# A change to a kernel

A Trainium2 kernel in raw Bass for eight cores. Each change is traced through the code before it is run; then its result is given, and at the end why.

## The inputs

From the reference program:

~~~python
D_MODEL = 2048
BATCH = 1
SEQ = 512
DEPTH = 1
MEM_LEN = 256
N_HEADS_A = 8
N_KV_A = 2
HEAD_DIM_A = 128
ATTN_WIDTH = N_HEADS_A * HEAD_DIM_A
KV_WIDTH = N_KV_A * HEAD_DIM_A
IDX_HEADS = 16
IDX_DIM = 64
TOPK_MAX = 256
BLOCK_Q = 128
REL_BUCKETS = 32
REL_MAX_DIST = 128
SSM_WIDTH = D_MODEL // 4
SSM_GROUP = 16
SSM_GROUPS = SSM_WIDTH // SSM_GROUP
SSM_STATE = 64
X_HEADS = 4
X_HEAD_DIM = 128
X_WIDTH = X_HEADS * X_HEAD_DIM
D_FF = (11 * D_MODEL) // 4
CONV_WIDTH = 3
EPS = 1e-6
IN_SPLITS = (ATTN_WIDTH, KV_WIDTH, KV_WIDTH, IDX_HEADS * IDX_DIM, IDX_DIM, IDX_HEADS, SSM_WIDTH, D_MODEL, D_MODEL)
IN_COLS = sum(IN_SPLITS)
kernel_name = "hybrid_dsa_s5_gated_block"
~~~

The reference program's inputs, by name, type and shape, before any split over the cores:

~~~text
x: float32 [1, 512, 2048]
mem: float32 [1, 256, 2048]
rel_bias: float32 [32, 8]
norm_mix: float32 [1, 2048]
w_in: float32 [1, 2048, 7248]
ssm_lambda_re: float32 [1, 32, 64]
ssm_lambda_im: float32 [1, 32, 64]
ssm_log_dt: float32 [1, 32]
ssm_b_re: float32 [1, 32, 64, 16]
ssm_b_im: float32 [1, 32, 64, 16]
ssm_c_re: float32 [1, 32, 16, 64]
ssm_c_im: float32 [1, 32, 16, 64]
ssm_d: float32 [1, 32, 16]
ssm_w_glu: float32 [1, 512, 512]
ssm_b_glu: float32 [1, 512]
w_branch_a: float32 [1, 1024, 2048]
w_branch_b: float32 [1, 512, 2048]
w_out: float32 [1, 2048, 2048]
norm_cross: float32 [1, 2048]
norm_mem: float32 [1, 2048]
w_cross_q: float32 [1, 2048, 512]
w_cross_kv: float32 [1, 2048, 1024]
w_cross_o: float32 [1, 512, 2048]
norm_ffn: float32 [1, 2048]
w_up: float32 [1, 2048, 11264]
ffn_conv_w: float32 [1, 3, 11264]
ffn_conv_b: float32 [1, 11264]
w_down: float32 [1, 5632, 2048]
norm_final: float32 [2048]
~~~

## The kernel

This version passes the check below. Parts that the changes do not touch are left out, as marked.

~~~python
from contextlib import ExitStack
import numpy as np
import concourse.bass as bass
from concourse import mybir
F32 = mybir.dt.float32
F32R = mybir.dt.float32r
ALU = mybir.AluOpType
ACT = mybir.ActivationFunctionType
AX_X = mybir.AxisListType.X
CORES = 8
P = 128
D = 2048
T = 512
KD = D // P
M = 256
MT = M // P
HEADS, KVH, DH = 8, 2, 128
# ... lines 18 to 21 left out
SB = SSM // P
GROUPS, GC, GP = 32, 16, 64
ST = GROUPS * GP // P
XH = 4
DFF = 11 * D // 4
FB = DFF // P
# ... lines 28 to 32 left out
OWN = T // CORES
HALO = 2
WIN = OWN + HALO
FIRST = T - WIN
G = 4
S = 32
SETS = 3
START = [HALO, HALO + S, 0]
LATEST = max(START)
HALF_P = P // 2
PER_BANK = 6
PARTS = [range(j * PER_BANK, min((j + 1) * PER_BANK, KD)) for j in range(3)]
# ... lines 45 to 58 left out
WIDE = 2048
SPLIT = WIDE // 2
RING = 7
QUARTER = KD // 4
INPUTS_AT = 3
UP_PASSES = DFF // (2 * T)
HALF = DFF - UP_PASSES * 2 * T
ENTRIES = 2 * FB
PARAMS = [("g_mix", KD), ("lam_re", ST), ("lam_im", ST), ("log_dt", ST), ("ident", P), ("same_token", P),
          ("g_cross", KD), ("g_mem", KD), ("g_ffn", KD), ("b_glu", SB), ("d_skip", SB), ("halo_on", 1),
          ("pick", G * G), ("conv_b", ENTRIES), ("conv_w", 3 * ENTRIES), ("causal", T)]
PCOL, NPARAM = {}, 0
for _name, _n in PARAMS:
# ... lines 72 to 84 stand in the diff
for _u, (_name, _n) in enumerate(STREAM):
    UNITS.setdefault(_name, []).append(_u)
    SIZES.append(_n)
    OFFSETS.append(_at)
    _at += _n * P
AT = {n: us[0] for n, us in UNITS.items()}
END = {n: us[-1] + 1 for n, us in UNITS.items()}
S5_SLOTS, LATE_SLOTS, MEM_SLOTS = 5, 3, 2
X_SLOT = RING
FIRST_S5 = X_SLOT + 1
# ... lines 95 to 122 stand in the diff
    with ctx:
        def sb(name, shape, dtype=F32):
            return ctx.enter_context(nc.sbuf_tensor(name, [P] + list(shape), dtype))
        def sb_parts(name, shape):
            with nc.sbuf_tensor(name, [P] + list(shape), F32) as plain:
                pass
            return plain, sb(name + "_parts", shape, F32R)
        ring, ring_parts = sb_parts("ring", [RING, WIDE])
# ... lines 131 to 135 left out
        def carve(area, *shapes):
            at, views = 0, []
# ... lines 138 to 143 left out
        late, late_parts = sb_parts("late", [KD * T])
# ... lines 145 to 149 left out
        s_in = sb("s_in", [SB, P])
# ... lines 151 to 161 left out
        bb_re, bb_im, cc, bbt, pw, pw_t, cs, bu, spin, s5t, lo, vsum, hi, xs = carve(s5_area, *shapes)
        ends = sb("ends", [2, SB, PRE])
        state = sb("state", [2, 4, SB])
        y_in = sb("y_in", [SB, WIN])
        y = sb("y", [SB, WIN])
        gel = sb("gel", [SB, WIN])
# ... lines 168 to 170 left out
        sig_b, sig_a = (a.rearrange("p s c -> p (s c)")[:, 0:KD * WIN].rearrange("p (k t) -> p k t", k=KD) for a in (rows, rows_x))
# ... lines 172 to 179 left out
        oc_rows, oc_t, squares = carve(rest, [SETS * P], [SETS * P], [T])
        mem_raw, mem_parts = (a[:, 0:mem_places].rearrange("p (b n k m) -> p b n k m", b=3, n=2, k=QUARTER)
                              for a in (x_area, x_area_parts))
        kct = x_area[:, MEM_SLOTS * WIDE:MEM_SLOTS * WIDE + XH * M].rearrange("p (h m) -> p h m", h=XH)
# ... lines 184 to 186 left out
        bias = vt[:, :, :].rearrange("p t c -> p (t c)").rearrange("p (j c) -> p j c", j=KVH)
        values = rows[:, 0:KVH, :].rearrange("p j t -> p (j t)")
        chain = [bu[:, :, :, :].rearrange("p n j t -> p (n j t)"), vsum[:, :, :, :, :].rearrange("p n j m c -> p (n j m c)")]
        s_last = score[:, :]
        res = s_rows
# ... lines 192 to 195 left out
        mem_norm = sb("mem_norm", [M + MT])
# ... lines 197 to 201 left out
        act_z = acc[:, :, :].rearrange("p s (k t) -> p s k t", k=KD)
        act_x = rows_x.rearrange("p s (k t) -> p s k t", k=KD)
# ... lines 204 to 206 left out
        hidden, newest = carve(x_area[:, MEM_SLOTS * WIDE:], [FB, OWN], [2 * T])
        taps = [relu[:, :, :].rearrange("p a c -> p (a c)"), window[:, :, :].rearrange("p k t -> p (k t)"), newest]
        gate = kit
        padded, = carve(rest, [16, WIN])
        gfin = norm[:, 0:T]
        bank = [ctx.enter_context(nc.psum_tensor(f"bank{i}", [P, T], F32)) for i in range(8)]
        left, right = bank[0:3], bank[3:6]
        s_bank = bank[0:4]
# ... lines 215 to 222 stand in the diff
                sems[name] = ctx.enter_context(nc.semaphore(name))
            return sems[name]
        def col(name, i=0, rows_=slice(0, P)):
            a = PCOL[name][0] + i
            return par[rows_, a:a + 1]
# ... lines 228 to 235 left out
        def query_moves(heads, src):
            own = src[:, :, HALO:WIN].rearrange("p h (s t) -> p h s t", t=S)
            return ((qt[:, 0:2, heads, :].rearrange("p s h t -> p h s t"), own), (qt[:, 2, heads, :], src[:, :, 0:S]))
        def part(a, j):
            return a[:, PARTS[j].start:PARTS[j].stop, :]
        def memory_keys(h):
# ... lines 242 to 255 stand in the diff
            if s < sets - 1:
                eng.wait_ge(sem(f"{name}_set"), s + 1)
            else:
                used(eng, name)
        def high(u, n=SPLIT):
            return ring_parts[:, SLOT[u], SPLIT:SPLIT + n]
        def low(u, n=SPLIT):
            return ring_parts[:, SLOT[u], 0:n]
        block = ctx.enter_context(nc.Block())
        @block.tensor
        def _(pe):
# ... lines 267 to 279 stand in the diff
                pe.wait_ge(sem("w_lo"), SPLITS.index(u) + 1)
                return high(u), low(u)
            def three(out_, l, r, start, stop):
# ... lines 283 to 293 stand in the diff
                        for g in range(G):
                            at = (k % per * G + g) * width
                            ins = mm(banks[n][S * g:S * (g + 1), 0:width], lhs(s, k), w[:, at:at + width],
                                     k == 0, k == tiles - 1)
                        if k == tiles - 1 and s != sets[-1]:
                            ins.then_inc(sem(f"{name}_set"), 1)
                    if k % per == per - 1:
                        ins.then_inc(sem("units_done"), 1)
# ... lines 302 to 308 left out
            def feature_unit(name, k, rhs, banks, ready=lambda j: None):
                units = len(UNITS[name])
                w = need(UNITS[name][k])
                for j, blocks in enumerate(PARTS):
                    if k == 0:
                        ready(j)
                    for b in blocks:
                        at = (b - blocks.start) * WIN
# ... lines 317 to 322 left out
                ins.then_inc(sem("units_done"), 1)
# ... lines 324 to 333 left out
            def s5_turn(q):
                def job():
                    pe.wait_ge(sem("powers_ready"), q + 1)
                    for n in range(2):
                        turn(f"powers{q}{n}", pw[:, n, :, :].rearrange("p j t -> p (j t)"), SB)
                return job
            def s5_past(q):
                def job():
                    pe.wait_ge(sem("s_kept"), QT)
                    for n in range(2):
                        copied(pe, f"powers{q}{n}")
                        b = fill(f"past{q}{n}")
                        for j in range(SB):
                            at = j * P + q * 2 * GC
                            ins = mm(b[:, j * PRE * 2 * GC:(j + 1) * PRE * 2 * GC], pw_t[:, n, j, :],
                                     s_rows[:, :, at:at + 2 * GC], True, True)
                        ended(ins, f"past{q}{n}")
                return job
            def s5_drive(q):
                def job():
                    copied(pe, "s_in")
                    r = slice(2 * GC * q, 2 * GC * (q + 1))
                    for n in range(2):
                        copied(pe, ("b_re", "b_im")[n])
                        b = fill(f"drive{q}{n}")
                        for j in range(SB):
# ... lines 360 to 365 stand in the diff
                    b = fill(f"y{q}")
                    r = slice(2 * GC * q, 2 * GC * (q + 1))
                    for j in range(SB):
                        for n in range(2):
                            ins = mm(b[r, j * WIN:(j + 1) * WIN], cc[:, n, j * SB + q, :], xs[:, n, j, :], n == 0, n == 1)
                    ended(ins, f"y{q}")
                return job
            def dots(s, r):
                def job():
                    for j in range(len(PARTS)):
                        pe.wait_ge(sem(f"q_kept{j}"), QUERY_MOVES[j])
                    pe.wait_ge(sem("index_keys"), 16)
                    b = fill(f"dots{s}{r}")
                    for g in range(G):
                        ins = mm(b[S * g:S * (g + 1), :], qi[:, r * G + g, START[s]:START[s] + S], kit[:, :], True, True)
                    ended(ins, f"dots{s}{r}")
# ... lines 382 to 388 left out
            def spread_mask(s):
                def job():
                    pe.wait_ge(sem("mask_done"), 1)
                    b = fill(f"mask{s}")
                    r = slice(S * s, S * (s + 1))
                    ended(mm(b[:, :], same_token[r, :], mask[r, :], True, True), f"mask{s}")
                return job
            TILES = [(kv, s) for s in range(SETS) for kv in range(KVH)]
            def logits(n):
                def job():
                    kv, s = TILES[n]
                    b = fill(f"logits{n}")
                    ended(mm(b[:, :], qt[:, s, kv * G:(kv + 1) * G, :].rearrange("p h t -> p (h t)"), kt[:, kv, :], True, True), f"logits{n}")
                return job
            def turn_prob(n):
                def job():
                    kv, s = TILES[n]
                    pe.wait_ge(sem("exp_done"), n + 1)
                    turn(f"prob{n}", biasm[:, kv * SETS + s, :], QT)
                return job
            def weigh(n):
                def job():
                    kv, s = TILES[n]
                    copied(pe, f"prob{n}")
                    b = fill(f"attn{n}")
                    for j in range(QT):
                        ins = mm(b[:, 0:P], prob_t[:, n % 2, j * P:(j + 1) * P], vt[:, j, kv * P:(kv + 1) * P],
                                 j == 0, j == QT - 1)
                    ended(ins, f"attn{n}")
                return job
            def mem_norms():
                pe.wait_ge(sem("mem_sq_read"), 4)
                b = fill("mem_norm")
                mm(b[:, 0:M], ones[:, :], mem_sum, True, True)
                for t in range(MT):
                    ins = mm(b[:, M + t:M + t + 1], mem_sum[:, t * P:(t + 1) * P], ones[:, 0:1], True, True)
                ended(ins, "mem_norm")
# ... lines 426 to 434 left out
                ins.then_inc(sem("units_done"), 1)
# ... lines 436 to 445 left out
                ins.then_inc(sem("units_done"), 1)
# ... lines 447 to 461 left out
            for u in range(KD // 2):
# ... lines 463 to 469 left out
                ins.then_inc(sem("units_done"), 1)
# ... lines 471 to 504 left out
            for k in range(KD):
# ... lines 506 to 508 left out
                for job in ga_jobs.get(k, ()):
                    job()
            def gb_ready(j):
                if j == 0:
                    pe.wait_ge(sem("q_kept2"), QUERY_MOVES[2])
# ... lines 514 to 529 stand in the diff
                    if k == 0 and h % 2 == 0:
# ... lines 531 to 565 stand in the diff
                    turn(f"{name}{s}", src[:, s, :], 4)
                def ready(s):
                    if s == 0:
                        turn_set(0)
                        turn_set(1)
                    if s == 1:
                        turn_set(2)
# ... lines 573 to 584 stand in the diff
                if s % 2 == 0:
                    b = fill(f"cross_logits{s // 2}")
                for h in range(XH):
                    at = s * P + h * S
# ... lines 589 to 600 left out
            for s in range(SETS):
                for t in range(MT):
                    for h in range(XH):
                        at = t * P + h * S
                        ins = mm(b[S * h:S * (h + 1), s * P:(s + 1) * P], xprob_t[:, s, at:at + S],
# ... lines 606 to 612 stand in the diff
                    for s in range(SETS):
                        pe.wait_ge(sem(f"up_rows{s}"), p - 1)
                if p == 0:
                    pe.wait_ge(sem("cq_rows"), SETS)
# ... lines 617 to 623 stand in the diff
                pe.wait_ge(sem(f"up_rows{s}"), UP_PASSES)
# ... lines 625 to 631 stand in the diff
        def _(sp):
            def load(u):
                n = SIZES[u]
                src = bass.AP(tensor=wstream.tensor, offset=OFFSETS[u], ap=[[n, P], [1, n]])
                sp.dma_start(slots[SLOT[u]][:, 0:n], src).then_inc(sem(f"raw{SLOT[u]}"), 16)
            for k in range(KD):
                sp.dma_start(xg[:, k, :], xt[:, k, :]).then_inc(sem(f"x_in{k}"), 16)
                if k % 2 == 0 and k // 2 < RING:
                    load(k // 2)
                if k == INPUTS_AT:
                    sp.dma_start(par[:, EARLY:], params[:, EARLY:]).then_inc(sem("params_in"), 16)
            for u in LOADS:
                if BEFORE[u] is not None:
                    sp.wait_ge(sem("units_done"), BEFORE[u] + 1)
                elif SLOT[u] == X_SLOT:
                    used(sp, "values")
                elif SLOT[u] == FIRST_S5:
                    sp.wait_ge(sem("gelu_done"), 1)
                elif SLOT[u] == FIRST_LATE:
                    sp.wait_ge(sem("heads_turned"), KVH * SETS)
# ... lines 652 to 658 stand in the diff
                sp.dma_start(out[:, s, :], rows[:, s, :]).then_inc(sem("out_stored"), 16)
            sp.wait_ge(sem("out_stored"), 32)
        @block.vector
        def _(dve):
# ... lines 663 to 667 left out
            def mult(out_, a, b):
                return nc.vector.tensor_tensor(out_, a, b, ALU.mult)
# ... lines 670 to 676 left out
            def inverse_root(y_, v, t, done, count):
# ... lines 678 to 684 left out
                dve.wait_ge(sem(done), count)
# ... lines 686 to 690 left out
            def split_low(u):
                n = SIZES[u]
                dve.wait_ge(sem("w_hi"), SPLITS.index(u) + 1)
                nc.vector.tensor_tensor(low(u, n), slots[SLOT[u]][:, 0:n], high(u, n).bitcast(F32), ALU.subtract).then_inc(
                    sem("w_lo"), 1)
# ... lines 696 to 786 left out
            read(nc.vector.tensor_copy(s_in[:, :, :], b[:, :].rearrange("p (j t) -> p j t", j=SB)), "s_in")
# ... lines 788 to 830 left out
            def scan(q):
                dve.wait_ge(sem("past_done"), q + 1)
                for j in range(SB):
                    mag = s5p[:, 18, SB * j + q:SB * j + q + 1].to_broadcast([P, P])
                    for n, (z, w) in enumerate(((s1, re), (s2, im))):
                        go(nc.vector.tensor_tensor_scan(z[:, j, :], mag, w[:, j, :], state[:, q % 2, n, j:j + 1], ALU.mult, ALU.add))
                gone()
# ... lines 838 to 851 left out
            def keep_y(q):
                b = filled(dve, f"y{q}")
                r = slice(2 * GC * q, 2 * GC * (q + 1))
                dve.wait_ge(sem("skip_ready"), 1)
                read(plus(y[r, :, :], b[r, 0:SB * WIN].rearrange("p (j t) -> p j t", j=SB), y_in[r, :, :]), f"y{q}")
# ... lines 857 to 949 left out
            for s in range(SETS):
# ... lines 951 to 955 left out
                plus(biasm[:, s, 0:T - d], bias[:, 0, d:], b[:, 0:T - d]).then_inc(sem("masked"), 1)
                read(plus(biasm[:, SETS + s, 0:T - d], bias[:, 1, d:], b[:, 0:T - d]), f"mask{s}")
            TILES = [(kv, s) for s in range(SETS) for kv in range(KVH)]
            def shift(n):
# ... lines 960 to 970 left out
            def normalise(n):
                dve.wait_ge(sem("exp_done"), n + 1)
                step(nc.vector.reciprocal(small[:, 40 + n:41 + n], small[:, 32 + n:33 + n]))
                kv, s = TILES[n]
                b = filled(dve, f"attn{n}")
                read(nc.vector.tensor_scalar(head_out[:, n % 2, :], b[:, 0:P], small[:, 40 + n:41 + n], None, ALU.mult), f"attn{n}")
                copied(dve, f"attn{n}")
                blocks(ya[:, kv * G:(kv + 1) * G, START[s]:START[s] + S],
                       head_out[:, n % 2, :].rearrange("p (b t) -> p b t", t=S)).then_inc(sem("heads_turned"), 1)
                dve.wait_ge(sem("heads_turned"), n + 1)
            def mem_norms():
                b = filled(dve, "mem_norm")
                v, t = mem_chain[:, 0, :], mem_chain[:, 1, :]
                read(nc.vector.tensor_scalar(v, b[:, 0:M + MT], 1.0 / D, EPS, ALU.mult, ALU.add), "mem_norm")
                copied(dve, "mem_norm")
                inverse_root(mem_norm[:, :], v, t, "mem_norm_ready", 1)
            def gelu(part):
# ... lines 988 to 994 left out
                else:
                    dve.wait_ge(sem("gelu_mid"), 1)
                    mult(gel[:, :, :], y[:, :, :], gel[:, :, :]).then_inc(sem("gelu_done"), 1)
# ... lines 998 to 1044 stand in the diff
                read(mult(dst[:, s, :, :].rearrange("p (g i) t -> p i g t", g=G), b, by), f"{name}{s}")
# ... lines 1046 to 1056 stand in the diff
                v, t = small[:, 80:83], small[:, 84:87]
                b = filled(dve, name)
                read(nc.vector.tensor_scalar(v, b[:, 0:SETS], 1.0 / D, EPS, ALU.mult, ALU.add), name)
# ... lines 1060 to 1066 stand in the diff
                sem("cq_rows"), 1)
            dve.wait_ge(sem("cq_rows"), SETS)
            blocks(cq_t, cq_rows).then_inc(sem("cq_turned"), 1)
# ... lines 1070 to 1082 left out
            for s in range(SETS):
                ins = nc.vector.tensor_scalar(oc_rows[:, s * P:(s + 1) * P], b[:, s * P:(s + 1) * P], small[:, 60 + s:61 + s], None,
                                              ALU.mult)
                if s == SETS - 1:
                    read(ins, "cross_out")
                else:
# ... lines 1089 to 1095 stand in the diff
                n = 4 if p < UP_PASSES else 2
                w = n * P
                e = 16 * p
                banks = (left, right)[p % 2]
                dve.wait_ge(sem("up_set"), 2 * p + 2)
                nc.vector.tensor_scalar(rows[:, 1, 0:w], banks[1][:, 0:w], small[:, 93:94], None, ALU.mult).then_inc(
# ... lines 1102 to 1105 left out
                for s in (2, 0, 1):
                    dve.wait_ge(sem(f"up_rows{s}"), p + 1)
                    blocks(padded[:, 0:f, START[s]:START[s] + S], rows[:, s, 0:w].rearrange("p (f t) -> p f t", t=S)).then_inc(
# ... lines 1109 to 1132 left out
        def _(act):
# ... lines 1134 to 1140 left out
            def split_high(u):
                n = SIZES[u]
                act.wait_ge(sem(f"raw{SLOT[u]}"), 16 * USE[u])
                copy(high(u, n), slots[SLOT[u]][:, 0:n]).then_inc(sem("w_hi"), 1)
# ... lines 1145 to 1153 left out
            def s5_inputs():
                for dst, src in ((b_raw[:, 0, :], b_re), (b_raw[:, 1, :], b_im),
                                 (cc[:, 0, :, :].rearrange("p j c -> p (j c)"), c_re),
                                 (cc[:, 1, :, :].rearrange("p j c -> p (j c)"), c_im), (rel_sb, rel), (onehot_sb, onehot)):
                    act.dma_start(dst, src).then_inc(sem("s5_in"), 16)
# ... lines 1159 to 1184 left out
            def s5_drive(q):
                for n in range(2):
                    b = filled(act, f"drive{q}{n}")
                    if q:
                        act.wait_ge(sem("states_ready"), q)
                    read(copy(bu[:, n, :, :], b[:, :].rearrange("p (j t) -> p j t", j=SB)), f"drive{q}{n}")
# ... lines 1191 to 1221 left out
            for dst, src in query_moves(slice(0, PER_BANK), features_of(q_bank, 0)):
                copy(dst, src).then_inc(sem("q_kept0"), 1)
            set_used(act, "q", 2)
            f = features_of(q_bank, 2)
            for h in range(2):
                r = slice(h * ID, (h + 1) * ID)
                copy(qi[r, HEADS + h:IH:2, :], f[r, :, :]).then_inc(sem("q_kept2"), 1)
# ... lines 1229 to 1242 left out
            for i in range(3):
                act.dma_start(mem_raw[:, i, 1, :, :], memt[:, QUARTER * i:QUARTER * (i + 1), :]).then_inc(sem(f"mem_in{i}"), 16)
            for j in range(len(PARTS)):
                set_used(act, "ga", j)
                nc.scalar.activation(part(sig_a, j), features_of(ga_bank, j), ACT.Sigmoid).then_inc(sem("gate_a_done"), 1)
            def mem_square(i):
                act.wait_ge(sem(f"mem_in{i}"), 16)
                if i:
                    act.wait_ge(sem("mem_sq_read"), i)
                else:
                    act.wait_ge(sem("weighed"), SETS * G)
                nc.scalar.activation(mem_sq[:, :, :].rearrange("p a b -> p (a b)"),
                                     mem_raw[:, i % 3, 1, :, :].rearrange("p k m -> p (k m)"), ACT.Square).then_inc(
                    sem("mem_sq_done"), 1)
            def mem_high(i):
                for k in range(QUARTER):
                    ins = copy(mem_parts[:, i % 3, 0, k, :], mem_raw[:, i % 3, 1, k, :], col("g_mem", QUARTER * i + k))
                ins.then_inc(sem("mem_hi_done"), 1)
# ... lines 1261 to 1266 left out
            def exp(n):
                kv, s = TILES[n]
                tile = biasm[:, kv * SETS + s, :]
                act.wait_ge(sem("shifted"), n + 1)
                nc.scalar.activation(tile, tile, ACT.Exp, bias=small[:, 24 + n:25 + n],
                                     accum_out=small[:, 32 + n:33 + n]).then_inc(sem("exp_done"), 1)
            def keep_prob(n):
                b = filled(act, f"prob{n}")
                if n >= 2:
                    filled(act, f"attn{n - 2}")
                read(copy(prob_t[:, n % 2, :], b[:, :]), f"prob{n}")
            def gelu(_):
# ... lines 1279 to 1322 stand in the diff
                    if first + s:
                        act.wait_ge(sem("row_squares"), first + s)
                    nc.scalar.activation(squares, res[:, s, :], ACT.Square, accum_out=small[:, 64 + s:65 + s]).then_inc(
# ... lines 1326 to 1329 left out
            for s in (0, 2):
                set_used(act, "cq", s)
                copy(cq_rows[:, s * P:(s + 1) * P], left[s][:, 0:P], small[:, 88 + s:89 + s]).then_inc(sem("cq_rows"), 1)
            for s in range(SETS):
                b = filled(act, f"cross_logits{s // 2}")
                act.wait_ge(sem("cross_max"), s // 2 + 1)
                ins = nc.scalar.activation(xprob[:, s, :], b[:, s % 2 * M:(s % 2 + 1) * M], ACT.Exp, scale=QS,
                                           bias=small[:, 52 + s:53 + s], accum_out=small[:, 56 + s:57 + s])
# ... lines 1338 to 1347 left out
            for p in range(UP_PASSES + 1):
# ... lines 1349 to 1351 left out
                banks = (left, right)[p % 2]
                for s in (0, 2):
                    if s == 0:
                        act.wait_ge(sem("up_set"), 2 * p + 1)
                    else:
                        act.wait_ge(sem("units_done"), AT["up"] + (KD * (p + 1) if p < UP_PASSES else KD * p + KD // 2))
                    if p:
                        act.wait_ge(sem("up_turned"), SETS * p)
                    copy(rows[:, s, 0:w], banks[s][:, 0:w], small[:, 92 + s:93 + s]).then_inc(sem(f"up_rows{s}"), 1)
# ... lines 1361 to 1534 left out
        first, n = 2 * T * p, (2 * T if p < UP_PASSES else HALF) // G
# ... lines 1536 to 1548 left out
    q, k, v, qi, ki, wi, s, ga, gb = np.split(w_in, cuts[:-1], axis=1)
    up = w_up[:, up_columns()]
    entries = entry_columns()
    hidden = np.concatenate([entries[:, 16 * p:16 * p + (8 if p < UP_PASSES else 4)] for p in range(UP_PASSES + 1)], axis=1)
    down = w_down[hidden.T.reshape(-1)]
    arrays = {"s": tiles(s, 2), "keys": tiles(np.concatenate([ki, wi, k], axis=1), 2), "values": tiles(v, 2),
              "q": tiles(np.concatenate([q, qi], axis=1), 1), "ga": tiles(ga, 1), "gb": tiles(gb, 1), "m": tiles(w_kv, 1),
              "wa": tiles(w_a[rows_of_heads(HEADS)], 1), "glu": tiles(w_glu, 4), "wb": tiles(w_b, 1), "wo": tiles(w_out, 1),
              "cq": tiles(w_q[:, by_quarters(XH, DH)], 4), "co": tiles(w_o[rows_of_heads(XH)], 1), "down": tiles(down, 1)}
    units = {name: list(a) for name, a in arrays.items()}
    units["up"] = [a for p in range(UP_PASSES) for a in tiles(up[:, p * WIDE:(p + 1) * WIDE], 1)]
    units["up"] += list(tiles(up[:, UP_PASSES * WIDE:], 2))
# ... lines 1561 to 1565 left out
    sets = np.stack([x[a:a + S] for a in START])
# ... lines 1567 to 1569 left out
    key = np.arange(T)
# ... lines 1571 to 1632 left out
~~~

## The check

Each version is built for the chip and then run in the instruction-level simulator with its race detector on. The run must end, and the outputs must be finite and agree with the reference within bounds. A version can fail by a data race, a semaphore race, a deadlock, NaN or inf, wrong values, a read of memory that it has not written, or a refusal by the build. The simulator fills memory that was never written with NaN and refuses most reads of bytes that still belong to an earlier tile. The race detector takes semaphore waits and drains, with what follows from them, as order. Queue order serves between TensorE's matmuls and transposes, except in the row-tile case below; on another engine it does not order a compute instruction's write after an earlier compute instruction's read, whatever the distance. It also counts as data races, when nothing orders them, two engines on one PSUM bank and 32-partition quadrant, reads included; two matmuls from different row tiles of one tiling mode into one bank and quadrant; and two Pool instructions in which different Q7 cores both read or both write the same 16 partitions, the cores being counted from each operand's start partition. A wait on an engine's compute instruction covers its earlier compute instructions. Most reads of SBUF or PSUM bytes last written under another tensor's name are refused, padding included.

## Change 1, to the kernel above

~~~diff
--- before.py
+++ after.py
@@ -72,13 +72,19 @@
     PCOL[_name] = (NPARAM, _n)
     NPARAM += _n
 EARLY = PCOL["ident"][0]
+M_FIRST, M_LAST = 4, 3
 STREAM = [("s", SPLIT)] * (KD // 2)
 for _ in range(KD // 2):
     STREAM += [("keys", 2 * KEYS), ("q", WIDE), ("q", WIDE)]
 for _ in range(KD // 2):
     STREAM += [("values", 2 * KVH * P), ("ga", WIDE), ("ga", WIDE)]
-STREAM += ([("gb", WIDE)] * KD + [("m", SPLIT)] * KD
-           + [("wa", WIDE)] * HEADS + [("glu", WIDE)] + [("wb", WIDE)] * SB + [("wo", WIDE)] * KD
+STREAM += [("gb", WIDE)] * KD + [("m", SPLIT)] * M_FIRST
+for _ in range(HEADS // 2):
+    STREAM += [("wa", WIDE)] * 2 + [("m", SPLIT)]
+STREAM += [("glu", WIDE)] + [("m", SPLIT)] * 2 + ([("wb", WIDE)] * 2 + [("m", SPLIT)]) * (SB // 2) + [("m", SPLIT)]
+for _ in range(M_LAST):
+    STREAM += [("wo", WIDE)] * 2 + [("m", SPLIT)]
+STREAM += ([("wo", WIDE)] * (KD - 2 * M_LAST)
            + [("cq", WIDE)] * 4 + [("co", WIDE)] * XH + [("up", WIDE)] * (UP_PASSES * KD + KD // 2) + [("down", WIDE)] * FB)
 UNITS, SIZES, OFFSETS = {}, [], []
 _at = 0
@@ -95,28 +101,26 @@
 FIRST_LATE = FIRST_S5 + S5_SLOTS
 FIRST_MEM = FIRST_LATE + LATE_SLOTS
 SLOTS = FIRST_MEM + MEM_SLOTS
-MEM_RING = 5
 def open_slots(u):
-    name = STREAM[u][0]
-    if u < AT["m"]:
-        return range(RING + 1 if u >= END["values"] + RING else RING)
-    if name == "m":
-        return range(MEM_RING)
-    x_slot = [X_SLOT] if u < AT["up"] + KD else []
-    if u < END["m"] + AHEAD:
-        return list(range(MEM_RING, RING)) + x_slot
-    return list(range(FIRST_S5, SLOTS)) + list(range(RING)) + x_slot
-AHEAD = RING + 1 - MEM_RING
-SLOT, USE, BEFORE, _last = [], [], [], {}
-for _u in range(len(STREAM)):
+    ring = list(range(RING))
+    if u < END["gb"]:
+        return ring + [X_SLOT] if u >= END["values"] + RING else ring
+    if STREAM[u][0] == "m":
+        return ring
+    late = list(range(FIRST_LATE, FIRST_MEM)) if u >= AT["wa"] + RING + 1 else []
+    s5 = list(range(FIRST_S5, FIRST_LATE)) if u >= AT["glu"] + RING + 1 + LATE_SLOTS else []
+    mem = list(range(FIRST_MEM, SLOTS)) if u >= END["m"] + FIRST_MEM else []
+    return late + s5 + mem + ring + ([X_SLOT] if u < AT["up"] + KD else [])
+M_AHEAD = 2.5
+ORDER = sorted(range(len(STREAM)), key=lambda u: u - M_AHEAD if STREAM[u][0] == "m" else u)
+SLOT, USE, BEFORE, _last = {}, {}, {}, {}
+for _u in ORDER:
     _slot = min(open_slots(_u), key=lambda s: _last.get(s, -1))
-    SLOT.append(_slot)
-    USE.append(SLOT.count(_slot))
-    BEFORE.append(_last.get(_slot))
+    SLOT[_u] = _slot
+    USE[_u] = list(SLOT.values()).count(_slot)
+    BEFORE[_u] = _last.get(_slot)
     _last[_slot] = _u
-_early = list(range(AT["m"], AT["m"] + MEM_RING)) + list(range(END["m"], END["m"] + AHEAD))
-LOADS = list(range(RING, AT["m"])) + sorted(_early, key=lambda u: BEFORE[u])
-LOADS += [u for u in range(RING, len(STREAM)) if u not in LOADS]
+LOADS = ORDER[RING:]
 SPLITS = [u for u, (n, _) in enumerate(STREAM) if n in ("s", "keys", "values", "m")]
 def layer(nc, wstream, xt, memt, params, xrows, gfinal, b_re, b_im, c_re, c_im, rel, onehot, strips, out):
     ctx = ExitStack()
@@ -215,8 +219,8 @@
         keys_bank, q_bank = [bank[4], bank[5], bank[3]], [bank[2], bank[1], bank[0]]
         values_bank, ga_bank = [bank[4], bank[5]], [bank[3], bank[2], bank[1]]
         gb_bank = [bank[0], bank[4], bank[5]]
-        mk_bank, mv_bank = [bank[3], bank[2]], [bank[1], bank[0]]
-        wa_bank, glu_bank, wb_bank = [bank[4], bank[5], bank[3]], bank[2], [bank[1], bank[0], bank[2]]
+        mk_bank, mv_bank = [bank[3], bank[2]], [bank[1], bank[6]]
+        wa_bank, wb_bank, wo_bank = [bank[0], bank[4], bank[5]], [bank[0], bank[4], bank[5]], [bank[0], bank[4], bank[5]]
         sems = {}
         def sem(name):
             if name not in sems:
@@ -242,14 +246,14 @@
             return mk_bank[h // 2][:, h % 2 * M:(h % 2 + 1) * M]
         fills = {}
         def filled(eng, name):
-            n = fills[name]
-            eng.wait_ge(sem(f"side_done{n % 2}"), n // 2 + 1)
-            return bank[6 + n % 2]
+            b, n = fills[name]
+            eng.wait_ge(sem(f"side_done{b}"), n + 1)
+            return bank[6 + b]
         def read(ins, name):
-            return ins.then_inc(sem(f"side_read{fills[name] % 2}"), 1)
+            return ins.then_inc(sem(f"side_read{fills[name][0]}"), 1)
         def copied(eng, name):
-            n = fills[name]
-            eng.wait_ge(sem(f"side_read{n % 2}"), n // 2 + 1)
+            b, n = fills[name]
+            eng.wait_ge(sem(f"side_read{b}"), n + 1)
         def used(eng, name):
             eng.wait_ge(sem("units_done"), END[name])
         def set_used(eng, name, s, sets=SETS):
@@ -267,13 +271,19 @@
             def need(u):
                 pe.wait_ge(sem(f"raw{SLOT[u]}"), 16 * USE[u])
                 return slots[SLOT[u]]
+            places = [0, 1]
+            filled_so_far = [0, 0]
             def fill(name):
-                n = fills[name] = len(fills)
-                if n >= 2:
-                    pe.wait_ge(sem(f"side_read{n % 2}"), n // 2)
-                return bank[6 + n % 2]
+                b = places.pop(0)
+                places.append(b)
+                n = filled_so_far[b]
+                filled_so_far[b] += 1
+                fills[name] = (b, n)
+                if n:
+                    pe.wait_ge(sem(f"side_read{b}"), n)
+                return bank[6 + b]
             def ended(ins, name):
-                ins.then_inc(sem(f"side_done{fills[name] % 2}"), 1)
+                ins.then_inc(sem(f"side_done{fills[name][0]}"), 1)
             def mm(out_, lhs, rhs, start, stop):
                 return nc.tensor.matmul(out_, lhs, rhs, start=start, stop=stop)
             def need_parts(u):
@@ -283,11 +293,11 @@
                 mm(out_, l[0], r[0], start, False)
                 mm(out_, l[0], r[1], False, False)
                 return mm(out_, l[1], r[0], False, stop)
-            def run(name, first, units, per, width, lhs, banks, sets=range(SETS), side={}, ready=lambda s: None):
-                tiles = units * per
+            def run(name, units, per, width, lhs, banks, sets=range(SETS), side={}, ready=lambda s: None):
+                tiles = len(units) * per
                 for k in range(tiles):
                     if k % per == 0:
-                        w = need(first + k // per)
+                        w = need(units[k // per])
                     for n, s in enumerate(sets):
                         if k == 0:
                             ready(s)
@@ -360,6 +370,12 @@
                             ins = mm(b[:, j * P:(j + 1) * P], bbt[r, n, j, :], s_in[r, j, :], True, True)
                         ended(ins, f"drive{q}{n}")
                 return job
+            def s5_drive_half(q, n):
+                r = slice(2 * GC * q, 2 * GC * (q + 1))
+                b = fill(f"drive{q}{n}")
+                for j in range(SB):
+                    ins = mm(b[:, j * P:(j + 1) * P], bbt[r, n, j, :], s_in[r, j, :], True, True)
+                ended(ins, f"drive{q}{n}")
             def s5_out(q):
                 def job():
                     pe.wait_ge(sem("states_ready"), q + 1)
@@ -514,16 +530,15 @@
                 else:
                     pe.wait_ge(sem("values_kept"), j)
             gb_jobs = {1: [spread_mask(0), spread_mask(1)], 2: [spread_mask(2)], 3: [turn_values, logits(0)], 4: [logits(1)],
-                       6: [turn_prob(0), logits(2)], 8: [turn_prob(1), weigh(0)], 9: [logits(3)], 10: [turn_prob(2), weigh(1)],
-                       11: [s5_out(1)], 12: [s5_drive(2)], 13: [logits(4)], 14: [turn_prob(3)], 15: [weigh(2)]}
+                       5: [turn_prob(0), logits(2)], 6: [turn_prob(1), weigh(0)], 7: [logits(3)], 8: [turn_prob(2), weigh(1)],
+                       9: [logits(4)], 10: [turn_prob(3), weigh(2)], 11: [s5_out(1), s5_drive(2)], 12: [logits(5)],
+                       13: [turn_prob(4), weigh(3)], 14: [turn_prob(5)], 15: [weigh(4)]}
             for k in range(KD):
                 feature_unit("gb", k, window_at, gb_bank, gb_ready)
                 for job in gb_jobs.get(k, ()):
                     job()
-            jobs = {0: [logits(5)], 1: [turn_prob(4)], 2: [weigh(3)], 4: [turn_prob(5)], 6: [weigh(4)], 8: [weigh(5)],
-                    9: [s5_out(2)], 10: [s5_drive(3)], 20: [s5_out(3)], 28: [mem_norms]}
-            for k in range(KD):
-                w = need_parts(AT["m"] + k)
+            def memory_unit(k):
+                w = need_parts(UNITS["m"][k])
                 pe.wait_ge(sem("mem_lo_done"), k // QUARTER + 1)
                 part_ = [mem_parts[:, k // QUARTER % 3, n, k % QUARTER, :] for n in range(2)]
                 for h in range(XH):
@@ -531,35 +546,51 @@
                         pe.wait_ge(sem("gate_a_done"), h // 2 + 1)
                     three(memory_keys(h), [a[:, h * P:(h + 1) * P] for a in w], part_, k == 0 and h % 2 == 0,
                           k == KD - 1 and h % 2 == 1)
-                for job in jobs.get(2 * k, ()):
-                    job()
                 for t in range(MT):
-                    if k == 0:
-                        pe.wait_ge(sem(("gate_a_done", "gate_b_done")[t]), (len(PARTS), 1)[t])
+                    if k == 0 and t == 0:
+                        pe.wait_ge(sem("gate_a_done"), len(PARTS))
+                    if k == 0 and t == 1:
+                        pe.wait_ge(sem("side_read0"), filled_so_far[0])
+                        places.remove(0)
                     ins = three(mv_bank[t][:, :], [a[:, t * P:(t + 1) * P] for a in part_],
                                 [a[:, XH * P:2 * XH * P] for a in w], k == 0, k == KD - 1)
                 ins.then_inc(sem("units_done"), 1)
-                for job in jobs.get(2 * k + 1, ()):
-                    job()
+            memory_unit(0)
+            weigh(5)()
+            memory_unit(1)
+            s5_out(2)()
+            memory_unit(2)
+            s5_drive_half(3, 0)
+            memory_unit(3)
+            s5_drive_half(3, 1)
             def wa_ready(j):
                 pe.wait_ge(sem("gate_b_done"), len(PARTS))
                 pe.wait_ge(sem("heads_turned"), KVH * SETS)
-                if j == 2:
-                    pe.wait_ge(sem("mem_keys"), 2)
             for k in range(HEADS):
                 feature_unit("wa", k, lambda i: ya[:, i, :], wa_bank, wa_ready)
+                if k % 2 == 1:
+                    memory_unit(M_FIRST + k // 2)
+                if k == 5:
+                    s5_out(3)()
             pe.wait_ge(sem("gelu_done"), 1)
-            pe.wait_ge(sem("mem_keys"), XH)
             w = need(AT["glu"])
+            b = fill("glu")
             for blk in range(SB):
                 for k in range(SB):
                     at = k * SSM + blk * P
-                    ins = mm(glu_bank[:, blk * WIN:(blk + 1) * WIN], w[:, at:at + P], gel[:, k, :], k == 0, k == SB - 1)
-            ins.then_inc(sem("units_done"), 1)
-            pe.wait_ge(sem("glu_done"), 1)
-            pe.wait_ge(sem("mem_values"), MT)
+                    ins = mm(b[:, blk * WIN:(blk + 1) * WIN], w[:, at:at + P], gel[:, k, :], k == 0, k == SB - 1)
+            ended(ins, "glu")
+            pe.sem_inc(sem("units_done"), 1)
+            memory_unit(8)
+            memory_unit(9)
+            def wb_ready(j):
+                pe.wait_ge(sem("glu_done"), 1)
+                pe.wait_ge(sem("a_gated"), len(PARTS))
             for k in range(SB):
-                feature_unit("wb", k, lambda i: y[:, i, :], wb_bank)
+                feature_unit("wb", k, lambda i: y[:, i, :], wb_bank, wb_ready)
+                if k % 2 == 1:
+                    memory_unit(10 + k // 2)
+            memory_unit(12)
             def turned_rows(name, src, sem_name, count):
                 def turn_set(s):
                     pe.wait_ge(sem(sem_name), count + s + 1)
@@ -573,12 +604,16 @@
                     copied(pe, f"{name}{s}")
                 return ready
             pe.wait_ge(sem("merged"), len(PARTS))
-            run("wo", AT["wo"], KD, 1, T, lambda s, k: sig_b[:, k, START[s]:START[s] + S], right)
+            run("wo", UNITS["wo"], 1, T, lambda s, k: sig_b[:, k, START[s]:START[s] + S], wo_bank,
+                side={1: [lambda: memory_unit(13)], 3: [lambda: memory_unit(14), mem_norms], 5: [lambda: memory_unit(15)]})
             def next_norm(name, n):
                 pe.wait_ge(sem("row_squares"), n)
                 b = fill(name)
                 ended(mm(b[:, 0:SETS], same_token, small[:, 64:64 + SETS], True, True), name)
-            run("cq", AT["cq"], 4, 4, P, lambda s, k: act_x[:, s, k, :], left, ready=turned_rows("cross", res, "res_ready", 0),
+            pe.wait_ge(sem("mem_keys"), XH)
+            pe.wait_ge(sem("mem_values"), MT)
+            places.insert(0, 0)
+            run("cq", UNITS["cq"], 4, P, lambda s, k: act_x[:, s, k, :], left, ready=turned_rows("cross", res, "res_ready", 0),
                 side={0: [lambda: next_norm("cross_norm", SETS)]})
             pe.wait_ge(sem("cq_turned"), 1)
             for s in range(SETS):
@@ -606,7 +641,7 @@
                                  vct[:, t, h * P:(h + 1) * P], t == 0, t == MT - 1)
             ended(ins, "cross_out")
             pe.wait_ge(sem("oc_turned"), 1)
-            run("co", AT["co"], XH, 1, T, lambda s, k: oc_t[:, s * P + k * S:s * P + (k + 1) * S], right)
+            run("co", UNITS["co"], 1, T, lambda s, k: oc_t[:, s * P + k * S:s * P + (k + 1) * S], right)
             for p in range(UP_PASSES + 1):
                 side = {} if p else {0: [lambda: next_norm("ffn_norm", 2 * SETS)]}
                 if p >= 2:
@@ -617,7 +652,7 @@
                 if p == 1:
                     pe.wait_ge(sem("res_ready"), 2 * SETS)
                 whole_pass = p < UP_PASSES
-                run("up", AT["up"] + p * KD, KD if whole_pass else KD // 2, 1 if whole_pass else 2, T if whole_pass else T // 2,
+                run("up", UNITS["up"][p * KD:(p + 1) * KD], 1 if whole_pass else 2, T if whole_pass else T // 2,
                     lambda s, k: act_z[:, s, k, :], (left, right)[p % 2], side=side,
                     ready=(lambda s: None) if p else turned_rows("ffn", res, "res_ready", SETS))
             for s in range(SETS):
@@ -625,7 +660,7 @@
             def hidden_ready(p):
                 return lambda: pe.wait_ge(sem("hidden_ready"), p + 1)
             hidden_ready(UP_PASSES - 1)()
-            run("down", AT["down"], FB, 1, T, lambda s, k: hidden[:, k, s * S:(s + 1) * S], left, sets=range(2),
+            run("down", UNITS["down"], 1, T, lambda s, k: hidden[:, k, s * S:(s + 1) * S], left, sets=range(2),
                 side={FB - HALF // P - 1: [hidden_ready(UP_PASSES)]})
             next_norm("final_norm", 2 * SETS + 2)
         @block.sync
@@ -652,7 +687,8 @@
                 elif SLOT[u] == FIRST_MEM:
                     used(sp, "m")
                 load(u)
-                if u == AT["m"] + QUARTER + MEM_RING - 1:
+                if u == UNITS["m"][QUARTER - 1] + RING + 1:
+                    sp.wait_ge(sem("units_done"), UNITS["m"][QUARTER - 1] + 1)
                     sp.dma_start(mem_raw[:, 0, 1, :, :], memt[:, 3 * QUARTER:, :]).then_inc(sem("mem_in3"), 16)
             for s in range(2):
                 sp.wait_ge(sem("scaled"), s + 1)
@@ -998,47 +1034,71 @@
             def memory(i):
                 mem_squares(i)
                 mem_low(i)
+            def split_memory(k):
+                split_low(UNITS["m"][k])
             shift(0)
             shift(1)
             unturn(1)
-            memory(0)
             shift(2)
+            normalise(0)
             scan(1)
-            normalise(0)
-            turn_back(1)
             shift(3)
             normalise(1)
+            turn_back(1)
+            shift(4)
+            memory(0)
+            normalise(2)
             keep_y(1)
-            shift(4)
-            split_low(AT["m"])
-            normalise(2)
-            split_low(AT["m"] + 1)
-            split_low(AT["m"] + 2)
-            jobs = {0: [(shift, 5)], 1: [(memory, 1)], 2: [(unturn, 2)], 3: [(scan, 2)], 4: [(normalise, 3)], 5: [(turn_back, 2)], 6: [(normalise, 4)],
-                    8: [(normalise, 5)], 9: [(keep_y, 2)], 10: [(memory, 2)], 12: [(mem_squares, 3)], 13: [(mem_low, 3)], 14: [(unturn, 3)],
-                    16: [(scan, 3)], 18: [(turn_back, 3)], 20: [(keep_y, 3)], 21: [(gelu, 0)], 22: [(gelu, 1)]}
-            for n in range(2 * KD):
-                if n % 2 == 0 and 2 < n // 2 + 2 < KD:
-                    split_low(AT["m"] + n // 2 + 2)
-                for job, i in jobs.get(n, ()):
-                    job(i)
-            mem_norms()
-            used(dve, "m")
-            for h in range(XH):
-                mult(kct[:, h, :], memory_keys(h), mem_norm[:, 0:M]).then_inc(sem("mem_keys"), 1)
-            dve.wait_ge(sem("gelu_done"), 1)
-            dve.wait_ge(sem("glu_sig"), SB)
-            mult(y[:, :, :], gel[:, :, :], y_in[:, :, :]).then_inc(sem("glu_done"), 1)
+            shift(5)
+            normalise(3)
+            unturn(2)
+            normalise(4)
+            split_memory(0)
+            scan(2)
+            split_memory(1)
+            normalise(5)
+            turn_back(2)
+            split_memory(2)
+            split_memory(3)
+            memory(1)
+            keep_y(2)
+            split_memory(4)
+            unturn(3)
+            split_memory(5)
+            scan(3)
+            split_memory(6)
+            turn_back(3)
+            split_memory(7)
+            keep_y(3)
+            gelu(0)
+            memory(2)
+            gelu(1)
+            split_memory(8)
+            split_memory(9)
             for j in range(len(PARTS)):
                 set_used(dve, "wa", j)
                 dve.wait_ge(sem("gate_a_done"), j + 1)
                 mult(part(sig_a, j), features_of(wa_bank, j), part(sig_a, j)).then_inc(sem("a_gated"), 1)
+            dve.wait_ge(sem("gelu_done"), 1)
+            copied(dve, "glu")
+            dve.wait_ge(sem("glu_sig"), SB - 1)
+            mult(y[:, :, :], gel[:, :, :], y_in[:, :, :]).then_inc(sem("glu_done"), 1)
+            split_memory(10)
+            split_memory(11)
+            memory(3)
+            split_memory(12)
             dve.wait_ge(sem("a_gated"), len(PARTS))
             for j in range(len(PARTS)):
                 set_used(dve, "wb", j)
                 dve.wait_ge(sem("gate_b_done"), j + 1)
                 step(mult(part(sig_b, j), features_of(wb_bank, j), part(sig_b, j)))
                 plus(part(sig_b, j), part(sig_a, j), part(sig_b, j)).then_inc(sem("merged"), 1)
+            for k in range(13, KD):
+                split_memory(k)
+            mem_norms()
+            used(dve, "m")
+            for h in range(XH):
+                mult(kct[:, h, :], memory_keys(h), mem_norm[:, 0:M]).then_inc(sem("mem_keys"), 1)
             def features(name, s, dst, gain):
                 b = filled(dve, f"{name}{s}")[:, :].rearrange("p (i g t) -> p i g t", i=4, g=G)
                 by = whole(gain).rearrange("p (g i) -> p i g", g=G).unsqueeze(3).to_broadcast([P, 4, G, S])
@@ -1046,11 +1106,11 @@
             def add_row(unit, banks, s, sets=SETS):
                 set_used(dve, unit, s, sets)
                 plus(res[:, s, :], res[:, s, :], banks[s][:, :]).then_inc(sem("res_ready"), 1)
-            def add_rows(unit, name, dst, gain):
-                add_row(unit, right, 0)
-                add_row(unit, right, 1)
+            def add_rows(unit, banks, name, dst, gain):
+                add_row(unit, banks, 0)
+                add_row(unit, banks, 1)
                 features(name, 0, dst, gain)
-                add_row(unit, right, 2)
+                add_row(unit, banks, 2)
                 features(name, 1, dst, gain)
                 features(name, 2, dst, gain)
             def row_norm(name, dst, count):
@@ -1060,7 +1120,7 @@
                 copied(dve, name)
                 inverse_root(dst, v, t, "row_norm", count)
             dve.wait_ge(sem("res_in"), 16)
-            add_rows("wo", "cross", act_x, "g_cross")
+            add_rows("wo", wo_bank, "cross", act_x, "g_cross")
             row_norm("cross_norm", small[:, 88:91], 1)
             set_used(dve, "cq", 1)
             nc.vector.tensor_scalar(cq_rows[:, P:2 * P], left[1][:, 0:P], small[:, 89:90], None, ALU.mult).then_inc(
@@ -1089,7 +1149,7 @@
                     step(ins)
             copied(dve, "cross_out")
             blocks(oc_t, oc_rows).then_inc(sem("oc_turned"), 1)
-            add_rows("co", "ffn", act_z, "g_ffn")
+            add_rows("co", right, "ffn", act_z, "g_ffn")
             row_norm("ffn_norm", small[:, 92:95], 2)
             mult(small[:, 94:95], small[:, 94:95], col("halo_on")).then_inc(sem("halo_masked"), 1)
             for p in range(UP_PASSES + 1):
@@ -1279,44 +1339,59 @@
                 act.wait_ge(sem("gelu_in"), 1)
                 t = spin[:, 0, :, 0:WIN]
                 nc.scalar.activation(gel[:, :, :], t, ACT.Sigmoid, scale=GELU_C).then_inc(sem("gelu_mid"), 1)
+            def split_memory(k):
+                split_high(UNITS["m"][k])
+            def memory(i):
+                mem_square(i)
+                mem_high(i)
             exp(0)
             exp(1)
             act.dma_start(res[:, :, :], xrows).then_inc(sem("res_in"), 16)
             keep_prob(0)
-            mem_square(0)
-            mem_high(0)
             exp(2)
             keep_prob(1)
             exp(3)
+            memory(0)
             keep_prob(2)
-            split_high(AT["m"])
-            s5_drive(2)
             exp(4)
             keep_prob(3)
-            for u in range(1, 3):
-                split_high(AT["m"] + u)
+            s5_drive(2)
+            exp(5)
+            keep_prob(4)
+            keep_prob(5)
+            memory(1)
             for j in range(len(PARTS)):
                 set_used(act, "gb", j)
                 nc.scalar.activation(part(sig_b, j), features_of(gb_bank, j), ACT.Sigmoid).then_inc(sem("gate_b_done"), 1)
-            act.wait_ge(sem("gate_b_done"), len(PARTS))
+            for k in range(3):
+                split_memory(k)
             act.dma_start(gfin, gfinal).then_inc(sem("gfin_in"), 16)
-            turns = {0: [(exp, 5), (mem_square, 1), (mem_high, 1)], 1: [(keep_prob, 4)], 4: [(keep_prob, 5)],
-                     9: [(mem_square, 2), (mem_high, 2)], 10: [(s5_drive, 3)], 11: [(mem_square, 3)],
-                     12: [(mem_high, 3)], 21: [(gelu, 0)]}
-            for n in range(2 * KD):
-                if n % 2 == 0 and n // 2 + 3 < KD:
-                    split_high(AT["m"] + n // 2 + 3)
-                for job, i in turns.get(n, ()):
-                    job(i)
+            split_memory(3)
+            s5_drive(3)
+            split_memory(4)
+            memory(2)
+            for k in range(5, 8):
+                split_memory(k)
+            gelu(0)
+            split_memory(8)
+            split_memory(9)
+            b = filled(act, "glu")
+            for j in range(SB):
+                ins = nc.scalar.activation(y_in[:, j, :], b[:, j * WIN:(j + 1) * WIN], ACT.Sigmoid, bias=col("b_glu", j))
+                if j < SB - 1:
+                    ins.then_inc(sem("glu_sig"), 1)
+                else:
+                    read(ins, "glu")
+            split_memory(10)
+            split_memory(11)
+            memory(3)
+            for k in range(12, KD):
+                split_memory(k)
             root(mem_norm[:, :])
             used(act, "m")
             act.wait_ge(sem("mem_norm_ready"), 1)
             for t in range(MT):
                 copy(vct[:, t, :], mv_bank[t][:, :], mem_norm[:, M + t:M + t + 1]).then_inc(sem("mem_values"), 1)
-            used(act, "glu")
-            for j in range(SB):
-                nc.scalar.activation(y_in[:, j, :], glu_bank[:, j * WIN:(j + 1) * WIN], ACT.Sigmoid,
-                                     bias=col("b_glu", j)).then_inc(sem("glu_sig"), 1)
             def row_squares(first, sets=range(SETS)):
                 for s in sets:
                     act.wait_ge(sem("res_ready"), first + s + 1)
~~~

### Trace

1. Hunks, in order.
- STREAM: 12 of the 16 `m` units are spread among wa, glu, wb and wo.
- Slots: `open_slots`, `ORDER`, `SLOT`, `USE` and `BEFORE` are rewritten.
- Banks: mv becomes 1 and 6; wa, wb and wo become 0, 4, 5.
- Side fills: a bank/count pair and a `places` list replace parity.
- PE: `run` takes a list; `s5_drive_half`, `memory_unit` and a glu side fill are new; glu counts with `pe.sem_inc(sem("units_done"), 1)`.
- SP: the fourth memt load moves and gains a wait.
- DVE and ACT: work is reordered; the glu sigmoid becomes a side read; `add_rows` takes banks.

2. STREAM against PE order. With b = AT["wa"], m0..m3 are b-4..b-1. Then come wa b, b+1, m4 b+2; wa, wa, m5 b+5; wa, wa, m6 b+8; wa, wa, m7 b+11; glu b+12; m8, m9; wb, wb, m10; wb, wb, m11, m12; then wo, wo, m13, and so on. PE runs `memory_unit(M_FIRST + k // 2)` at odd wa k, 8 and 9 after glu, `10 + k // 2` after odd wb k, 12, then sides 1, 3 and 5 of wo. Does every count equal the stream index? Yes, provided each unit increments once, in order.

3. Slots. `m` uses ring slots only, as `high` and `low` need. m7 has key b+8.5, so it loads after b+8. `min` picks the oldest holder, and SP waits `BEFORE[u] + 1`. The first late-slot unit is b+9, because b+8 is m6; it waits `heads_turned` 6. That needs `weigh(5)`, after m0, which is already loaded. The first S5-slot unit is b+23, a wo unit, and waits `gelu_done`; that needs `s5_out(3)`, behind m6. The memory slots need `used(sp, "m")`, behind units loaded earlier. No load cycle appears. What else occupies the late area stands in omitted lines.

4. Fourth memt load. It is at u = m3+8 = b+7, after `units_done` reaches m3+1. PE read quarter 0 after `mem_lo_done`, so raw and parts buffer 0 are finished. ACT `memory(3)` follows the split of m11, and `mem_in3` orders its writes. This closes.

5. Bank 6. At m0, t = 1, PE executes `pe.wait_ge(sem("side_read0"), filled_so_far[0])`, then removes place 0. Could a read in bank 6 wait on PE work after that? `keep_prob(5)` and `normalise(4)` are satisfied by jobs in gb, and DVE runs `normalise(4)` before `split_memory(0)`. No. The place returns only after `mem_keys` 4 and `mem_values` 2, so ACT's reads of banks 1 and 6 precede cross fills. This closes.

6. Other banks. wa enters 0, 4, 5 after `gate_b_done` 3; wb after `a_gated` 3; wo after `merged` 3. cq enters 0, 1, 2 after the memory waits and the row-ready waits of wo. Keys use 3 and 2, values 1 and 6, and the remaining side fills use 7. No two engines meet in one bank without a wait.

7. Deadlock walk. m1 needs DVE `scan(2)` and `split_memory(1)`, both available. y2 follows m1; `keep_y(2)` follows DVE `memory(1)`, which ACT supplies before gb's sigmoids. `drive30` waits for y2's read; m3's split is already before that. y3 follows m6, and its DVE predecessors, splits through m6, need no y3. `gelu_done` releases glu. The glu fill waits for y3's read in bank 7. `glu_sig` receives three increments and `copied(dve, "glu")` covers the fourth sigmoid, so SB - 1 is right. `wb_ready` needs `a_gated` and `glu_done`, both before `split_memory(10)`. No cycle.

8. Memory normalisation. PE's `mem_norms` follows m14 and needs `mem_sq_read` 4; DVE's `memory(3)` is before that. DVE splits 13 to 15 before reading the fill. ACT splits to 15 before `root`. kct overlays mem buffer 2 in x_area, but is written after `used(dve, "m")`, which waits for m15. This closes.

9. ACT's removed `gate_b_done` self-wait stood before the DMA into `gfin`. The last gb sigmoid still waits for END["gb"]. Earlier users of `norm` are in omitted lines, so this place is undecided.

10. Glu's count. The last matmul carries `ended(ins, "glu")`; the unit is counted by
`pe.sem_inc(sem("units_done"), 1)`.
All other unit increments shown ride on matmuls. Is the separate increment ordered after them? The Trainium skill's PSUM page says the sequencer waits only for dispatch, so a standalone sequencer increment with no wait or drain before it is not a completion signal. No drain or wait stands between the glu matmuls and this line.

11. Which increments may still be pending? Before glu, PE waits `gelu_done`, a raw count and `side_read1`. The first and third reach back through y3, which PE issues after wa k=5 and m6. None covers wa k=6, wa k=7 or m7, at b+9, b+10 and b+11. After m6 the count is b+9. In order, it goes b+10, b+11, b+12 (m7), b+13 (glu). If the glu increment lands early, the same total is reached with one matmul unit still unfinished.

12. Is there a wait that this can meet? DVE executes `set_used(dve, "wa", 2)`, hence `units_done >= END["wa"]` = b+11. With wa k=6 counted and glu's early increment, the count is b+11 while wa k=7 has not finished; DVE would then read bank 5 too early. SP also waits `BEFORE[u] + 1` on this semaphore before refilling slots, including the slot that glu itself reads. `copied(dve, "glu")` comes after the wa wait and does not help it.

13. Could the next unit repair the order? m8's increment comes later and cannot order an earlier one. "A wait on an engine's compute instruction covers its earlier compute instructions" applies once a wait names that instruction's increment; it does not stop two increments of one semaphore from being exchanged. Queue order between TensorE instructions is granted for their accesses, while `sem_inc` is a sequencer action. How the simulator times `sem_inc` on this queue is not printed, which leaves some room for a pass.

14. Forecast. The bank moves, the slots and the handshakes close. The one unclosed place is the glu count: waits on `units_done` can be met by the standalone increment in place of a matmul's. A semaphore race is forecast to be met first, ahead of any data race it would permit on bank 5 or a ring slot.

Verdict before the run: it fails with a semaphore race (chance of passing: 42 in 100).

### Result

The version failed with a semaphore race.

~~~text
SemaphoreRace: PE (I-3024) increments semaphore 103:units_done from 88 to 89 and is not ordered after DVE (I-6778)'s wait for it >= 87, which can be met by PE (I-2984) (incremented it to 87) and also by this update: on hardware the wait may pass after either.
~~~

## Trying a fix

Steps 10 to 12 found it. `END["wa"]` is 87, so I-2984, to 87, is wa k=7; m7 makes 88 and I-3024, to 89, is glu's `sem_inc`. Nothing orders it after DVE's wait or wa k=7's completion. A wait for glu's last matmul before it supplies that order.

~~~diff
--- before.py
+++ after.py
@@ -581,4 +581,5 @@
                     ins = mm(b[:, blk * WIN:(blk + 1) * WIN], w[:, at:at + P], gel[:, k, :], k == 0, k == SB - 1)
             ended(ins, "glu")
+            filled(pe, "glu")
             pe.sem_inc(sem("units_done"), 1)
             memory_unit(8)
~~~

The new wait is met only by glu's last matmul, and it covers wa k=7 and m7. The standalone count then follows every increment counted before it, and glu's reads of its weight slot are finished before a refill. No total changes, and the wait needs nothing behind it on PE, so it adds no cycle. The risk is a fault that this one hid: the gfin load or a late-area slot, both resting on omitted lines. Chance of passing: 74 in 100.

The patched version passed the check.

The pass confirms that the standalone count raced and that a wait for glu's last matmul orders it; the patched version was not run on a chip. The patch cures the fault. It gives up an overlap: PE issues nothing of `memory_unit(8)` until glu's matmuls have completed. The count could instead ride on glu's last matmul, with another handshake for ACT. The forecast's risks in the `gfin` load and the late area were guesses at left-out lines.

## Why change 1 failed

The deciding rule is on the Trainium skill's PSUM page: a sequencer-only instruction waits until earlier engine instructions are dispatched, not completed, while an increment attached to a matmul fires on completion, and matmuls complete in order. Before the change, glu's `units_done` increment rode on its last matmul in `glu_bank`. On a chip, DVE or SP could proceed too early (not run).

The trace in hindsight. Steps 10 to 12 decided it, by the real cause, and they hold. The count of 85 after m6, plus wa k=6, plus the early increment, gives 87, and `wa_bank` ends in bank 5.

The result settles step 13's doubt about how the simulator treats `sem_inc` here: as unordered with the wait.

Step 3's late area and step 9's removed `gate_b_done` wait rested on left-out lines. The patched version touches neither and passes, so neither fails the check.

To carry over. When a matmul's one attached increment is given to a new semaphore and the old count moves to a standalone `sem_inc`, check whether a wait on the old count can be met by that increment before earlier matmuls complete. An increment that the wait does not count is safe where it is ordered after the wait, or after the increments that the wait counts. An increment that the wait does count must itself follow the completion of the work that it stands for.
